# A change to a kernel

A Trainium2 kernel in raw Bass. Each change is traced through the code before it is run; then its result is given, and at the end why.

## The inputs

From the reference program:

~~~python
D_MODEL = 1024
BATCH = 1
SEQ = 512
DEPTH = 1
DEC_BATCH = 8
DEC_SEQ = 4
PAST_LEN = 2048
PAGE_SIZE = 128
HEAD_DIM = 64
N_MLSTM_HEADS = 8
N_NSA_HEADS = 8
N_KV_HEADS = 2
GQ = N_NSA_HEADS // N_KV_HEADS
MLSTM_W = N_MLSTM_HEADS * HEAD_DIM
NSA_W = N_NSA_HEADS * HEAD_DIM
MIX_WIDTH = MLSTM_W + NSA_W
KV_W = N_KV_HEADS * HEAD_DIM
MLSTM_CHUNK = 64
MLSTM_CONV = 4
CMP_BLOCK = 32
SEL_BLOCK = 64
SEL_TOPK = 16
WINDOW = 512
NSA_QBLOCK = 64
N_BUCKETS = 32
MAX_DISTANCE = 128
D_FF = 2688
FFN_CONV = 3
ALPHA = (2.0 * DEPTH) ** 0.25
BETA = (8.0 * DEPTH) ** -0.25
LN_EPS = 1e-5
IN_SIZES = (2 * MLSTM_W, MLSTM_W, MLSTM_W, N_MLSTM_HEADS, N_MLSTM_HEADS,
            NSA_W, KV_W, KV_W, KV_W, KV_W, KV_W, KV_W, 3 * N_NSA_HEADS)
IN_WIDTH = sum(IN_SIZES)
kernel_name = "hymba_mlstm_nsa_convffn_decode_step"
~~~

The reference program's inputs, by name, type and shape:

~~~text
x_prompt: float32 [1, 512, 1024]
x_sample: float32 [8, 4, 1024]
cache_nsa_kv: float32 [160, 128, 4, 2, 64]
cache_win_kv: float32 [8, 512, 2, 2, 64]
state_mlstm_c: float32 [8, 8, 64, 64]
state_mlstm_n: float32 [8, 8, 64]
state_mlstm_m: float32 [8, 8]
state_mlstm_conv: float32 [8, 3, 1024]
state_ffn_conv: float32 [8, 2, 5376]
page_table: int32 [8, 16]
w_in: float32 [1024, 3368]
b_in: float32 [3368]
mlstm_conv_w: float32 [4, 1024]
mlstm_conv_b: float32 [1024]
mlstm_norm_w: float32 [512]
nsa_pool_w: float32 [2, 32, 2]
rel_bias: float32 [32, 8]
w_out: float32 [1024, 1024]
ln1_w: float32 [1024]
ln1_b: float32 [1024]
w_up: float32 [1024, 5376]
b_up: float32 [5376]
ffn_conv_w: float32 [3, 5376]
ffn_conv_b: float32 [5376]
w_down: float32 [2688, 1024]
b_down: float32 [1024]
ln2_w: float32 [1024]
ln2_b: float32 [1024]
~~~

## The kernel

This version passes the check below. Parts that the changes do not touch are left out, as marked.

~~~python
import math
from contextlib import ExitStack
import numpy as np
import concourse.bass as bass
from concourse import mybir
F32 = mybir.dt.float32
F32R = mybir.dt.float32r
I32 = mybir.dt.int32
ALU = mybir.AluOpType
ACT = mybir.ActivationFunctionType
AX = mybir.AxisListType.X
D = 1024
KD = D // 128
T = 512
QT = T // 128
NB, TS = 8, 4
# ... lines 17 to 19 left out
NT = T + NS
HALF = T // 2
H, HD = 8, 64
# ... lines 23 to 36 left out
PAIRS, LAG = QT * 2 * GQ, 2
# ... lines 38 to 49 left out
Z_MQ, Z_MK, Z_MO, Z_MV = 11, 15, 19, 23
# ... lines 51 to 57 left out
COL, NCOL = table(("b_in", ZT), ("mconv_w", 32), ("mconv_b", 8), ("norm_w", 4), ("ln1_w", 8), ("ln1_b", 8),
                  ("b_up", UP), ("fconv_w", 3 * UP), ("fconv_b", UP), ("b_down", 8), ("ln2_w", 8), ("ln2_b", 8))
C128, NC128 = table(("ident", 128), ("causal", 128), ("avg", 128), ("ones", 128), ("hblk", 8), ("onehot", 580),
# ... lines 61 to 68 left out
def constants():
    f = np.float32
    p = np.arange(128)
    c = {"ident": np.eye(128), "causal": np.where(p[None, :] >= p[:, None], 0, NEG), "avg": np.full((128, 128), 1 / D),
# ... lines 73 to 146 left out
TURN = {b: n for n, b in enumerate(b for half in decode_halves() for b in score_sets_of(*half) + bundles_of(*half))}
BUNDLE = {b: n for n, b in enumerate(b for half in decode_halves() for b in bundles_of(*half))}
# ... lines 149 to 159 left out
def layer(nc, a):
    with ExitStack() as ctx:
# ... lines 162 to 165 left out
        def large(suffix, dt):
            return [(name + suffix, shape, dt) for name, shape in (
# ... lines 168 to 171 left out
                ("mixt", [128, KD, NT]),
# ... lines 173 to 176 left out
        xt, zt, wring, whi_f, mixt, arena = (sb(*t) for t in large("", F32))
# ... lines 178 to 196 left out
        var = sb("var", [128, 32])
        epsc = sb("epsc", [128, 1])
# ... lines 199 to 205 left out
        bank = [q4[i // 2][:, i % 2, :] for i in range(8)]
# ... lines 207 to 212 left out
        def vec(name, i, p0=0, p1=128):
            n = COL[name][0] + i
            return col[p0:p1, n:n + 1]
# ... lines 216 to 218 left out
        ident, causal, avg, ones = k128("ident"), k128("causal"), k128("avg"), k128("ones")
        tv = arena[:, 0:2080].rearrange("p (i h c) -> p i h c", i=QT, h=H)
        tk = arena[:, 2080:4640].rearrange("p (i c) -> p i c", i=QT + 1)
        tkv = arena[:, 4640:7200].rearrange("p (i k c) -> p i k c", i=QT + 1, k=4)
        tb = arena[:, 7200:11296].rearrange("p (h x) -> p h x", h=H)
        flat_mixt = mixt[:, :, :].rearrange("p k c -> p (k c)")
# ... lines 225 to 229 left out
        ctv = smem[:, 0:2048].rearrange("p (c n) -> p c n", c=4)
# ... lines 231 to 235 left out
        rows = mixt[0:40, 0:4, :].rearrange("p k c -> p (k c)")[:, 0:2048].rearrange("p (s c) -> p s c", s=2)
        hc = zt[:, Z_MV:Z_MV + 4, :].rearrange("p k c -> p (k c)")[:, 0:2048].rearrange("p (j h d) -> p j h d", j=4, h=H)
# ... lines 238 to 248 left out
        qm = flat_nq[:, 0:1152].rearrange("p (t b x) -> p t b x", t=4, b=NB)
# ... lines 250 to 279 left out
        s32 = flat_nq[0:32, 1152:1312]
# ... lines 281 to 306 left out
        xt_lo, mixt_lo, zt_lo = xt_r, mixt_r, zt_r
        arena_hi = wide(arena_r)
        mix_hi = [arena_r[:, n:n + 4 * NT].rearrange("p (k c) -> p k c", k=4) for n in (0, 4640)]
# ... lines 310 to 319 left out
        x_hi, x_lo, m_hi, m_lo = sem("x_hi"), sem("x_lo"), sem("m_hi"), sem("m_lo")
# ... lines 321 to 334 left out
        ml_st, ml_ce, ml_v, ml_cb, ml_n, ml_wv = (sem(n) for n in ("ml_st", "ml_ce", "ml_v", "ml_cb", "ml_n", "ml_wv"))
        ml_sd, ml_hn, ml_t, ml_mx = (sem(n) for n in ("ml_sd", "ml_hn", "ml_t", "ml_mx"))
        sd_in, sd_pe, sd_dve, sd_x, sd_e, sd_at = (sem(n) for n in ("sd_in", "sd_pe", "sd_dve", "sd_x", "sd_e", "sd_at"))
        sd_int, sd_iv, sd_hn, sd_vx, sd_u, sd_cn = (sem(n) for n in ("sd_int", "sd_iv", "sd_hn", "sd_vx", "sd_u", "sd_cn"))
        sd_end, sd_qz, sd_qm, sd_sc, sd_cm = (sem(n) for n in ("sd_end", "sd_qz", "sd_qm", "sd_sc", "sd_cm"))
# ... lines 340 to 387 left out
        def bc(ap, n):
            return ap.unsqueeze(len(ap.shape)).broadcast_to(list(ap.shape) + [n])
# ... lines 390 to 393 left out
        def high(eng, out, src):
            return eng.activation(out, src, ACT.Copy)
        def low(eng, out, src, hi):
            return eng.tensor_tensor(out, src, hi.bitcast(F32), ALU.subtract)
        def split_hi(act, i):
# ... lines 399 to 402 left out
            high(act, whi[:, i % 2, 0:w], wring[:, i % RING, 0:w]).then_inc(w_hi, 1)
        def split_lo(dve, i):
            dve.wait_ge(w_hi, i + 1)
            w = ITEMS[i][2]
            low(dve, wring_r[:, i % RING, 0:w], wring[:, i % RING, 0:w],
# ... lines 408 to 484 left out
        def _(sp):
# ... lines 486 to 510 left out
            for n in range(ZT):
# ... lines 512 to 518 left out
                if n == Z_MO + 1:
# ... lines 520 to 528 left out
            sp.dma_start(ctv, a["ct"]).then_inc(sd_in, 16)
            sp.dma_start(ntv, a["nt"]).then_inc(sd_in, 16)
# ... lines 531 to 533 left out
            sp.wait_ge(np_mx, QT)
            sp.dma_start(n0, a["n0"]).then_inc(sd_in, 16)
            sp.wait_ge(ml_ce, QT)
            sp.dma_start(a["out_c_p"], carried[:, QT % 2]).then_inc(st_cp, 16)
            sp.wait_ge(ml_mx, 4)
# ... lines 539 to 542 left out
            sp.dma_start(a["out_m_s"], s32[:, 24:32]).then_inc(stored, 16)
# ... lines 544 to 548 left out
            sp.dma_start(a["out_c_s"], ctv).then_inc(st_cs, 16)
# ... lines 550 to 568 left out
        def _(pool):
# ... lines 570 to 588 left out
            for s in range(2):
                pool.tensor_copy(by_block(rows[0:8, s]).rearrange("p (q t) c -> p q t c", q=2),
                                 bc(by_head(ident[0:8, 0:8]), 128)).then_inc(ml_rc, 1)
            pool.wait_ge(ml_rc, 2)
            def masked_rows(c):
# ... lines 594 to 596 left out
                pool.tensor_tensor(by_block(rows[32:40, c % 2]).rearrange("p (q t) c -> p q t c", q=2),
                                   gm_neg[:, 128 * c:128 * c + 128].unsqueeze(1).unsqueeze(1).broadcast_to([8, 2, 4, 128]),
                                   bc(by_head(ident[32:40, 32:40]), 128), ALU.mult).then_inc(ml_r, 1)
# ... lines 600 to 607 left out
            pool.wait_ge(tok_k_ev, 2 * (QT + 1))
            pool.wait_ge(stored, 16 * 3)
            for i in range(QT):
                pool.wait_ge(tok_v_ev, i + 1)
                pool.tensor_tensor(wv[:, i, :, :], tv[:, i, :, :], bc(emp[:, 64 + 8 * i:72 + 8 * i], HD + 1),
# ... lines 613 to 616 left out
            pool.memset(qm, 0.0).then_inc(sd_qz, 1)
            pool.wait_ge(sd_sc, 2)
            pool.wait_ge(sd_in, 48)
            pool.wait_ge(sd_int, 2)
            for t in range(4):
                c3 = ctv[:, t, :].rearrange("p (b e) -> p b e", b=NB)
                pool.tensor_tensor(c3, c3, bc(scb[:, 8 * t:8 * t + 8], HD), ALU.mult).then_inc(sd_cm, 1)
# ... lines 624 to 632 left out
        def _(act):
            def link(ins):
                step(act, "act", ins)
            act.dma_start(col[:, :], a["cols"]).then_inc(consts, 16)
            def x_high(k):
                act.wait_ge(xin[k // 2], 16)
                high(act, arena_hi[:, k, :], xt[:, k, :]).then_inc(x_hi, 1)
# ... lines 640 to 651 left out
            def conv_rows(m):
# ... lines 653 to 660 left out
                act.activation(u[:, 3:515].rearrange("p (c t) -> p c t", c=2), q4[n % 2][:, :, 0:HALF],
                               ACT.Identity, bias=vec("b_in", n))
                act.activation(us[:, :, 3:7], q4[n % 2][:, 1, HALF:HALF + NS].rearrange("p (b t) -> p b t", b=NB),
                               ACT.Identity, bias=vec("b_in", n)).then_inc(z_act, 1)
            def sigmoid_rows(n):
                if n == Z_G:
                    dst, src, b = gsig[:, :], q4[n % 2][G_N:G_N + 24], vec("b_in", n, G_N, G_N + 24)
                else:
                    dst, src, b = zt[:, n, :], q4[n % 2], vec("b_in", n)
                act.activation(dst[:, 0:T].rearrange("p (c t) -> p c t", c=2), src[:, :, 0:HALF],
                               ACT.Sigmoid, bias=b)
                act.activation(dst[:, T:NT], src[:, 1, HALF:HALF + NS], ACT.Sigmoid, bias=b).then_inc(z_act, 1)
# ... lines 673 to 704 left out
            def window_exp(g):
                act.wait_ge(nw_x, g + 1)
                act.activation(sw, sw, ACT.Exp, bias=st[:, 0:1], accum_out=st[:, 1:2]).then_inc(nw_e, 1)
            def cmp_exp_d(p):
                act.wait_ge(nc_x, p + 1)
                act.activation(pc, pc, ACT.Exp, bias=st[:, 4:5], accum_out=st[:, 5:6]).then_inc(nc_e, 1)
# ... lines 711 to 714 left out
            def selected_exp(p):
                act.wait_ge(ns_x, p + 1)
                act.activation(score[:, p, :], score[:, p, :], ACT.Exp, bias=st[:, 8:9],
# ... lines 718 to 758 left out
            for n in range(ZT):
# ... lines 760 to 764 left out
                for _, half in steps[0:1]:
                    decode_half(*half)
                if n == Z_G:
                    act.wait_ge(consts, NCONST)
                if n == Z_G or Z_MO <= n < Z_MO + 4:
# ... lines 770 to 772 left out
                for _, half in steps[1:2]:
                    decode_half(*half)
                if Z_MQ < n <= Z_MQ + 8:
                    silu(n - Z_MQ - 1)
                if n == 1:
                    act.wait_ge(g_pre, 1)
                    link(act.activation(lnb[:, :], gf, ACT.Abs))
                    link(act.activation(lnb[:, :], lnb[:, :], ACT.Exp, scale=-1.0))
                    act.activation(lnb[:, :], lnb[:, :], ACT.Ln, bias=1.0).then_inc(g_ln, 1)
# ... lines 782 to 784 left out
                if n == 4:
# ... lines 786 to 788 left out
                    act.activation(emp[:, 0:32], gcol[:, 32:64], ACT.Exp, scale=-1.0)
                    act.activation(emp[:, 64:160], emp[:, 64:160], ACT.Exp).then_inc(g_em, 1)
                for _, half in steps[2:]:
                    decode_half(*half)
            def token_columns(i):
                n = 128 if i < QT else NS
                act.wait_ge(tok_t, 3 * i + 2)
                act.activation(tk[0:n, i, :], bank[3][0:n, :], ACT.Copy, scale=QS).then_inc(tok_k_ev, 1)
# ... lines 797 to 807 left out
            def probs(m):
                w, slot = 128 * (m // 8) + 128, m % 3
                act.wait_ge(np_x, m + 1)
                for g in range(NG):
                    v = pb[:, slot, g, 0:w]
                    act.activation(v, v, ACT.Exp, bias=mxs[:, 4 + slot, g:g + 1],
# ... lines 814 to 819 left out
                    act.wait_ge(np_t, NG * m + g + 1)
                    act.activation(ptb[:, m % 2, g, 0:w], bank[4 + g][:, 0:w], ACT.Copy).then_inc(np_te, 1)
            for m in range(PAIRS + LAG):
                i, c = m // 8, m % 8
                if m < 2:
                    for n in ((0, 1, 2), (3, 4))[m]:
                        token_columns(n)
                if m == 2:
                    act.wait_ge(np_kv, 1)
                    act.activation(kcp, bank[6][:, 0:16], ACT.Copy).then_inc(np_kvs, 1)
                if 2 < m < 4 * QT + 2 and m % 4 == 3:
                    act.wait_ge(ml_x, (m - 3) // 4 + 1)
                    act.activation(wx, wx, ACT.Exp).then_inc(ml_w, 1)
                if m >= LAG:
                    probs_t(m - LAG)
                if m < PAIRS:
                    probs(m)
                if m < PAIRS and c == 5:
# ... lines 838 to 845 stand in the diff
            for i in range(2):
                split_hi(act, I_OUT + i)
            act.wait_ge(sd_x, 1)
            act.activation(gmk, gmk, ACT.Exp)
            act.wait_ge(sd_x, 2)
            act.activation(s32[:, 64:96], s32[:, 32:64], ACT.Exp).then_inc(sd_e, 1)
            act.wait_ge(sd_pe, 5)
            act.activation(at_sb, bank[4][0:32, 0:256], ACT.Copy).then_inc(sd_at, 1)
# ... lines 854 to 861 stand in the diff
                shift = norm_rows[n][0]
                act.activation(shift[:, 0:T].rearrange("p (c t) -> p c t", c=2), q4[2][:, :, 0:HALF], ACT.Copy, scale=float(KD))
                act.activation(shift[:, T:NT], q4[2][:, 1, HALF:HALF + NS], ACT.Copy, scale=float(KD)).then_inc(ln_act, 1)
            def squared(base, m):
                act.wait_ge(ln_d, shifted_rows(base // KD, m))
                if m >= 2:
                    act.wait_ge(ln_a, (KD - 1) * (base // KD) + m - 1)
                act.activation(norm_rows[base // KD][2 if m == 0 else 3], xt[:, m, :], ACT.Square).then_inc(ln_q, 1)
            def raw_high(m):
                act.activation(raw_hi[:, m, 0:NT], xt[:, m, :], ACT.Identity, scale=vec("ln1_w", m)).then_inc(rw_hi, 1)
            def root(n):
                act.wait_ge(ln_dve, 2 * n + 1)
                act.activation(tok5[:, :], tok5[:, :], ACT.Sqrt, bias=epsc[:, :]).then_inc(ln_act, 1)
            for m in range(KD):
                if m == 1:
                    shifted(0)
                    squared(0, 0)
                    raw_high(0)
                    high(act, raw_hi[:, :, NT], col[:, COL["ln1_w"][0]:COL["ln1_w"][0] + KD])
                    high(act, raw_hi[:, :, NT + 1], col[:, COL["ln1_b"][0]:COL["ln1_b"][0] + KD]).then_inc(rw_hi, 1)
# ... lines 882 to 892 left out
            def gated_hi(i):
                act.wait_ge(f_done, i + 1)
                high(act, f_hi_of(i), zt[:, i, :]).then_inc(f_hi, 1)
            for n in range(UP):
# ... lines 897 to 914 left out
                act.activation(u[:, 2:514], t[:, 0:T], ACT.Identity, bias=b, scale=-1.0)
                act.activation(us[:, :, 2:6], t[:, T:NT].rearrange("p (b t) -> p b t", b=NB), ACT.Identity,
                               bias=b, scale=-1.0).then_inc(f_u, 1)
                act.wait_ge(f_u, n + 1)
                act.activation(tf[:, n % 4, 0:560], u[:, 0:560], ACT.Identity, bias=vec("fconv_b", n),
                               scale=vec("fconv_w", n)).then_inc(f_one, 1)
# ... lines 921 to 941 left out
            act.activation(s4[:, 0:1], epsc[:, :], ACT.Sqrt)
            root(1)
            for m in range(KD):
                act.wait_ge(ln_u, m + 1)
                act.activation(xt[:, m, :], xt[:, m, :], ACT.Identity, bias=vec("ln2_b", m),
                               scale=vec("ln2_w", m)).then_inc(ln_y, 1)
        @block.vector
        def _(dve):
            def link(ins):
                step(dve, "dve", ins)
            def x_low(k):
                dve.wait_ge(x_hi, k + 1)
                low(dve, xt_lo[:, k, :], xt[:, k, :], arena_hi[:, k, :]).then_inc(x_lo, 1)
# ... lines 955 to 960 left out
            dve.memset(epsc[:, :], EPS)
            def rows_conv(m):
# ... lines 963 to 966 left out
                link(dve.tensor_scalar(t, u[:, 0:568], vec("mconv_w", m), vec("mconv_b", m), ALU.mult, ALU.add))
                for j in range(1, 3):
                    link(dve.scalar_tensor_tensor(out=t, in0=u[:, j:568 + j], scalar=vec("mconv_w", 8 * j + m),
# ... lines 970 to 973 left out
                dve.scalar_tensor_tensor(out=t, in0=u[:, 3:571], scalar=vec("mconv_w", 24 + m),
                                         in1=t, op0=ALU.mult, op1=ALU.add).then_inc(conv_done, 1)
            def rows_out(n):
                dve.wait_ge(w_used, n + 1)
                s2 = QS if Z_NQ <= n < Z_NQ + 4 else 1.0
                dve.tensor_scalar(zt[:, n, 0:T].rearrange("p (c t) -> p c t", c=2), q4[n % 2][:, :, 0:HALF],
                                  vec("b_in", n), s2, ALU.add, ALU.mult)
                dve.tensor_scalar(zt[:, n, T:NT], q4[n % 2][:, 1, HALF:HALF + NS], vec("b_in", n), s2,
                                  ALU.add, ALU.mult).then_inc(z_dve, 1)
            def gates_in():
                dve.wait_ge(w_used, Z_G + 1)
                dve.wait_ge(gl_set, 2)
                for dst, p in ((gi, G_I), (gf, G_F)):
                    src, b = q4[Z_G % 2][p:p + 8], vec("b_in", Z_G, p, p + 8)
# ... lines 988 to 999 left out
            def gate_maxima():
# ... lines 1001 to 1003 left out
                dve.tensor_tensor(ga[:, 512:544].rearrange("p (c h) -> p c h", h=H), bc(gm[:, 127:T:128], H),
                                  ident[0:8, 0:8].unsqueeze(1).broadcast_to([8, QT, H]), ALU.mult)
# ... lines 1006 to 1044 left out
            def gate_over_sum(g, k, c):
                link(dve.reciprocal(st[:, c + 2:c + 3], st[:, c + 1:c + 2]))
# ... lines 1047 to 1091 left out
            def select(p):
# ... lines 1093 to 1100 left out
                for u in range(QUADS):
                    s3 = score[:, p, 512 * u:512 * u + 512].rearrange("p (n c) -> p n c", n=8)
                    dve.tensor_tensor_reduce(out=s3, in0=s3, in1=bc(left[:, 8 * u:8 * u + 8], PAST // NBLK), scale=1.0,
# ... lines 1104 to 1151 left out
            for n in range(ZT):
                for _, half in HALVES[n]:
                    decode_half(*half)
# ... lines 1155 to 1173 left out
            def token_columns(i):
                dve.wait_ge(tok_t, 3 * i + 1)
                if i < QT:
# ... lines 1177 to 1179 left out
            def cmp_scores(i):
# ... lines 1181 to 1192 left out
                dve.tensor_tensor(v, v, bc(cmx, n), ALU.subtract).then_inc(np_cx, 1)
            def cmp_probs(i):
# ... lines 1195 to 1198 left out
                link(dve.reciprocal(gsc, den[:, 0:8]))
                link(dve.tensor_tensor(gsc, gsc, gcol[:, 96 + 24 * i:104 + 24 * i], ALU.mult))
                dve.tensor_tensor(v, v, bc(gsc, 4 * i + 4), ALU.mult).then_inc(np_cp, 1)
            def logits(m):
# ... lines 1203 to 1207 left out
                for g in range(NG):
                    ins = dve.tensor_tensor_reduce(out=pb[:, slot, g, 0:w], in0=bank[g][:, 0:w],
                                                   in1=tb[:, GQ * g + j, 384 - 128 * i:512], scale=1.0, scalar=-3e38,
# ... lines 1211 to 1213 left out
            def gated(m):
                i, k, j, slot = m // 8, m // 4 % 2, m % 4, m % 3
                dve.wait_ge(np_e, NG * m + 2)
                link(dve.reciprocal(dens[:, 4 + slot, :], dens[:, slot, :]))
# ... lines 1218 to 1221 left out
            def mixed(i):
                dve.wait_ge(np_pv, 8 * i + 8)
                dve.tensor_copy(mixt[:, 4:8, 128 * i:128 * i + 128],
# ... lines 1225 to 1232 left out
            def carry(c):
# ... lines 1234 to 1239 left out
                link(dve.tensor_tensor(comb, by_token_row(0, 260, 4), bc(by_head(emp[:, 96 + 8 * c:104 + 8 * c]), HD + 1),
                                       ALU.mult))
                link(dve.tensor_tensor(made, kept, bc(rescale[:, 4 * c:4 * c + 4].rearrange("p (b t) -> p b t", b=2), HD + 1),
# ... lines 1243 to 1249 left out
            def divided(c):
# ... lines 1251 to 1260 left out
                link(dve.reciprocal(r, d))
                hv = hc[:, c, :, :].rearrange("p (t q) d -> p q t d", q=2)
                ins = dve.tensor_tensor(hv, num[:, :, :, 0:HD], bc(r, HD), ALU.mult)
# ... lines 1264 to 1268 left out
            def centred_heads(c):
                hv, s8 = hc[:, c, :, :], s4[:, 0:8]
                link(dve.tensor_reduce(s8, hv, AX, ALU.add))
                link(dve.scalar_tensor_tensor(out=hv, in0=bc(s8, HD), scalar=-1.0 / HD, in1=hv,
                                              op0=ALU.mult, op1=ALU.add))
            def head_variance(c):
                link(dve.tensor_tensor(sq, hc[:, c, :, :], hc[:, c, :, :], ALU.mult))
                dve.tensor_reduce(var[:, 8 * c:8 * c + 8], sq, AX, ALU.add).then_inc(ml_n, 1)
# ... lines 1277 to 1283 left out
            for g in range(GROUPS):
                dve.tensor_copy(mixt[:, 4:8, T + 16 * g:T + 16 * g + 16], mixd[:, g])
            dve.wait_ge(prep, 3)
            dve.wait_ge(tb_in, 16)
            for m in range(PAIRS + 2):
                i, c = m // 8, m % 8
                if c == 3 and i >= 1:
                    mixed(i - 1)
                if m < PAIRS:
                    logits(m)
                if 1 <= m <= PAIRS:
                    gated(m - 1)
                if m < 2:
                    for n in ((0, 1, 2), (3, 4))[m]:
                        token_columns(n)
                if m == 2:
                    dve.wait_ge(np_kv, 1)
                    dve.tensor_tensor(vblk, bank[7][:, 0:HD].unsqueeze(1).broadcast_to([128, H, HD]),
                                      bc(k128("hblk"), HD), ALU.mult).then_inc(np_kvs, 1)
                if m < PAIRS and c == 4:
                    cmp_scores(i)
                if m < PAIRS and c == 6:
                    cmp_probs(i)
                if 2 <= m < 4 * QT + 2:
                    mlstm[(m - 2) % 4]((m - 2) // 4)
                if 6 <= m < 4 * QT + 6 and m % 4 == 2:
# ... lines 1310 to 1329 stand in the diff
            link(dve.tensor_tensor(G_, gcol[0:32, 72:80], F_, ALU.subtract))
            g3 = gd.rearrange("p (h s) -> p h s", h=H)
            w3 = gmk.rearrange("p (h s) -> p h s", h=H)
            dve.tensor_tensor(g3, bc(G_, 32), ident[0:32, 0:32].unsqueeze(1).broadcast_to([32, 8, 32]),
                              ALU.mult).then_inc(sd_dve, 1)
            dve.wait_ge(sd_pe, 2)
            link(dve.tensor_tensor(w3, bank[7][0:32, 64:320].rearrange("p (h s) -> p h s", h=H),
                                   k32("maskb").unsqueeze(1).broadcast_to([32, 8, 32]), ALU.add))
            link(dve.tensor_reduce(M_, w3, AX, ALU.max))
            dve.tensor_tensor(M_, M_, m0, ALU.max).then_inc(sd_dve, 1)
            dve.wait_ge(sd_dve, 2)
            dve.tensor_tensor(w3, w3, bc(M_, 32), ALU.subtract).then_inc(sd_x, 1)
            link(dve.tensor_tensor(MT, F_, M_, ALU.add))
            dve.tensor_tensor(X1, m0, M_, ALU.subtract)
            dve.tensor_scalar(XN, MT, -1.0, None, ALU.mult)
            dve.wait_ge(sd_pe, 4)
            dve.tensor_tensor(X3, G_, bank[7][0:32, 8:16], ALU.subtract)
            dve.tensor_tensor(X4, m0, bank[7][0:32, 8:16], ALU.subtract).then_inc(sd_x, 1)
            dve.wait_ge(sd_e, 1)
# ... lines 1349 to 1351 left out
            dve.tensor_tensor(gd[:, 0:64].rearrange("p (h b) -> p h b", h=H), bc(SCE, NB),
                              k32("selb").unsqueeze(1).broadcast_to([32, H, NB]), ALU.mult)
            dve.tensor_tensor(wvs.rearrange("p (h d) -> p h d", h=H), tvs.rearrange("p (h d) -> p h d", h=H),
                              bc(WKE, HD), ALU.mult)
            dve.tensor_tensor(wks.rearrange("p (h d) -> p h d", h=H), tk[0:32, QT, :].rearrange("p (h d) -> p h d", h=H),
                              bc(WKE, HD), ALU.mult).then_inc(sd_dve, 1)
            dve.wait_ge(sd_dve, 4)
            def expand(h):
                if h >= 4:
                    dve.wait_ge(sd_u, h - 3)
                dve.tensor_tensor(vexp[:, h % 4, :].rearrange("p (b e) -> p b e", b=NB),
                                  wvs[:, HD * h:HD * h + HD].unsqueeze(1).broadcast_to([32, NB, HD]),
                                  bc(k32("bm"), HD), ALU.mult).then_inc(sd_vx, 1)
            dve.tensor_reduce(DN, aa.rearrange("p (h s) -> p h s", h=H), AX, ALU.add)
            q8 = tmp[:, 0, :].rearrange("p (h b) -> p h b", h=H)
            link(dve.tensor_tensor(q8, bank[5][0:32, 256:320].rearrange("p (h b) -> p h b", h=H),
                                   k32("bm").unsqueeze(1).broadcast_to([32, 8, 8]), ALU.mult))
            link(dve.tensor_reduce(QN, q8, AX, ALU.add))
# ... lines 1370 to 1378 stand in the diff
                split_lo(dve, I_OUT + i)
            for c in range(2):
                dve.wait_ge(sd_int, c + 1)
                out = inter.rearrange("p (t c) d -> p c t d", c=2)[:, c]
                wi = WI.rearrange("p (t c) -> p c t", c=2)[:, c]
                dve.tensor_tensor(out, bank[2 + c][0:32, 0:256].rearrange("p (t d) -> p t d", t=4), bc(wi, HD),
                                  ALU.mult).then_inc(sd_iv, 1)
            dve.wait_ge(sd_iv, 2)
            dve.wait_ge(sd_pe, 6)
            link(dve.tensor_tensor(hcs, inter, bank[6][0:32, :].rearrange("p (h d) -> p h d", h=H), ALU.add))
            dve.wait_ge(sd_dve, 5)
            link(dve.tensor_scalar(T1, DN, -1.0, None, ALU.mult))
            link(dve.tensor_tensor(T1, T1, DN, ALU.max))
            link(dve.tensor_tensor(T1, T1, EM, ALU.max))
            link(dve.reciprocal(T1, T1))
            link(dve.tensor_tensor(hcs, hcs, bc(T1, HD), ALU.mult))
            link(dve.tensor_reduce(T1, hcs, AX, ALU.add))
            link(dve.scalar_tensor_tensor(out=hcs, in0=bc(T1, HD), scalar=-1.0 / HD, in1=hcs,
                                          op0=ALU.mult, op1=ALU.add))
            link(dve.tensor_tensor(sqs, hcs, hcs, ALU.mult))
            dve.tensor_reduce(VS, sqs, AX, ALU.add).then_inc(sd_hn, 1)
            dve.wait_ge(sd_pe, 7)
            for c in range(2):
                p = slice(64 * c, 64 * c + 64)
                dve.tensor_copy(scb[p].rearrange("p (t b) -> p t b", t=4),
                                bank[7][p, 320:384].rearrange("p (t c b) -> p c t b", t=4, c=2)[:, c]).then_inc(sd_sc, 1)
            link(dve.tensor_copy(sc8[:, :], bank[7][0:8, 384:392]))
            dve.wait_ge(sd_at, 2)
            link(dve.reciprocal(VS, VS))
            dve.tensor_tensor(hcs, hcs, bc(VS, HD), ALU.mult).then_inc(sd_hn, 1)
            dve.wait_ge(sd_pe, 9)
            for t in range(4):
                last = dve.scalar_tensor_tensor(out=mixt[:, t, T:NT], in0=bank[4][:, 32 * t:32 * t + 32],
# ... lines 1412 to 1419 stand in the diff
            n3 = n0.rearrange("p (h d) -> p h d", h=H)
            link(dve.tensor_tensor(n3, n3, bc(sc8[:, :], HD), ALU.mult))
            dve.wait_ge(sd_pe, 8)
            dve.tensor_tensor(n3, n3, bank[5][0:8, :].rearrange("p (h d) -> p h d", h=H), ALU.add).then_inc(sd_end, 1)
            def state_added(t):
                dve.wait_ge(sd_cm, t + 1)
                dve.wait_ge(sd_u, 2 * t + 2)
                dve.tensor_tensor(ctv[:, t, :], ctv[:, t, :], bank[6 + t % 2], ALU.add).then_inc(sd_cn, 1)
            def residual(base, m):
                t = xt[:, m, :]
                if base == 0:
                    if m == 0:
                        dve.wait_ge(xin2, 16 * KD)
                    else:
                        link(dve.scalar_tensor_tensor(out=t, in0=t, scalar=ALPHA, in1=norm_rows[0][0], op0=ALU.mult,
                                                      op1=ALU.subtract))
                else:
                    link(dve.tensor_tensor(t, raw_lo[:, m, 0:NT].bitcast(F32), raw_hi[:, m, 0:NT].bitcast(F32), ALU.add))
                    link(dve.tensor_tensor(t, t, rstd, ALU.mult))
                    link(dve.scalar_tensor_tensor(out=t, in0=mean, scalar=vec("ln1_w", m), in1=t, op0=ALU.mult,
                                                  op1=ALU.subtract))
                    link(dve.tensor_scalar(t, t, -ALPHA, var[:, m:m + 1], ALU.mult, ALU.add))
# ... lines 1442 to 1468 left out
            def raw_low(m):
                dve.wait_ge(rw_hi, m + 1 if m == 0 else m + 2)
                dve.scalar_tensor_tensor(out=raw_lo[:, m, 0:NT], in0=xt[:, m, :], scalar=vec("ln1_w", m),
                                         in1=raw_hi[:, m, 0:NT].bitcast(F32), op0=ALU.mult,
                                         op1=ALU.subtract).then_inc(rw_lo, 1)
            def variance(n):
                dve.wait_ge(ln_pe, pe_stat(n, "tokens"))
                link(dve.tensor_copy(var[:, 8:13], bank[6][:, 0:5]))
                link(dve.tensor_tensor(var[:, 8:13], var[:, 8:13], var[:, 8:13], ALU.mult))
                dve.tensor_tensor(tok5[:, :], bank[7][:, 0:5], var[:, 8:13], ALU.subtract).then_inc(ln_dve, 1)
            def inverse(n):
                dve.wait_ge(ln_act, act_stat(n, "root"))
                link(dve.reciprocal(tok5[:, :], tok5[:, :]))
                dg = scaled[0]
                dve.tensor_tensor(by_block(dg[:, 0:T]), ident.unsqueeze(1).broadcast_to([128, 4, 128]),
                                  bc(tok5[:, 0:4], 128), ALU.mult)
                dve.tensor_tensor(dg[:, T:NT], ident[:, 128 - NS:128], tok5[:, 4:5].broadcast_to([128, NS]),
                                  ALU.mult).then_inc(ln_dve, 1)
            for m in range(KD):
                if m == 1:
# ... lines 1489 to 1491 left out
                    for c, name in ((NT, "ln1_w"), (NT + 1, "ln1_b")):
                        low(dve, raw_lo[:, :, c], col[:, COL[name][0]:COL[name][0] + KD], raw_hi[:, :, c])
# ... lines 1494 to 1508 left out
            def gated_lo(i):
                dve.wait_ge(f_hi, i + 1)
                low(dve, zt_lo[:, i, :], zt[:, i, :], f_hi_of(i)).then_inc(f_lo, 1)
# ... lines 1512 to 1519 left out
            def scaled_rows(n):
# ... lines 1521 to 1527 left out
                dve.tensor_scalar(rowsum[:, n % 2:n % 2 + 1], p[:, 1, HALF + NS + 1:HALF + NS + 2], vec("b_up", n), None,
# ... lines 1529 to 1535 left out
            def convolved(n):
                dve.wait_ge(f_one, n + 1)
                u, t = uf[:, n % 4, :], tf[:, n % 4, 0:560]
                link(dve.scalar_tensor_tensor(out=t, in0=u[:, 1:561], scalar=vec("fconv_w", UP + n),
                                              in1=t, op0=ALU.mult, op1=ALU.add))
                dve.scalar_tensor_tensor(out=t, in0=u[:, 2:562], scalar=vec("fconv_w", 2 * UP + n),
# ... lines 1542 to 1557 left out
            dve.tensor_scalar(var[:, 0:8], col[:, COL["ln1_b"][0]:COL["ln1_b"][0] + KD], ALPHA, None, ALU.mult)
            link(dve.tensor_tensor(mean, mean, rstd, ALU.mult))
            link(dve.tensor_tensor(var[:, 0:8], var[:, 0:8], col[:, COL["b_down"][0]:COL["b_down"][0] + KD], ALU.add))
# ... lines 1561 to 1595 left out
        def _(pe):
# ... lines 1597 to 1639 left out
            def window_keys(g, i):
                t = bundle("keys", g, i)
                for w in range(2):
                    chunk = on_chip(g, i, w)
                    for k in range(2):
                        mm = pe.transpose(t[:, 256 * w + 128 * k:256 * w + 128 * k + 128], chunk[:, 128 * k:128 * k + 128],
                                          ident)
                mm.then_inc(nd_t, 1)
            def page_keys(g, i):
                t = bundle("keys", g, i)
                for k in range(4):
                    mm = pe.transpose(t[:, 128 * k:128 * k + 128], on_chip(g, i, k)[:, 256:384], ident)
                mm.then_inc(nd_t, 1)
            def compress(g, i):
# ... lines 1654 to 1656 left out
                for e in range(2):
                    for h in range(NG):
                        for k in range(4):
                            pg = pages[:, ring_item(g, i, k) % PAGE_RING, 128 * e + 64 * h:128 * e + 64 * h + 64]
                            mm = pe.matmul(bank[4][32 * k:32 * k + 32, 128 * s + 64 * e:128 * s + 64 * e + 64],
                                           wslide[:, e, h, 12 - 4 * u:44 - 4 * u], pg, start=(i == 0 and e == 0 and h == 0),
                                           stop=(u == QUADS - 1), skip_group_check=True)
# ... lines 1664 to 1678 left out
            def new_values():
                pe.wait_ge(z_dve, Z_WV)
                t = bundle("new_values")
                pe.transpose(t[0:32, 0:128], zt[:, Z_SV, T:NT], ident)
                pe.transpose(t[0:32, 128:256], zt[:, Z_WV, T:NT], ident).then_inc(nd_t, 1)
            def cmp_keys_t(p):
                t = bundle("cmp_keys", p)
                pe.wait_ge(nd_ce, p + 1)
                for s in range(SG):
                    mm = pe.transpose(t[:, 128 * s:128 * s + 128], craw[:, s].rearrange("p e c -> p (e c)"), ident)
# ... lines 1689 to 1696 left out
            def window_t(g, new):
                pe.wait_ge(nw_p, g + 1)
                t = bundle("window", g, new)
                if new:
                    mm = pe.transpose(t[0:32, 0:128], sw[:, 512:544], ident)
                else:
                    for k in range(4):
                        mm = pe.transpose(t[:, 128 * k:128 * k + 128], sw[:, 128 * k:128 * k + 128], ident)
                mm.then_inc(nd_t, 1)
            def output(s, probs, v, start=False, stop=False):
                return pe.matmul(bank[7][ROWS * s:ROWS * s + ROWS, 0:128], probs[:, ROWS * s:ROWS * s + ROWS], v,
                                 start=start, stop=stop, skip_group_check=True)
# ... lines 1709 to 1720 left out
            def importance_t(p):
# ... lines 1722 to 1725 left out
                pe.transpose(t[:, 128:256], pext, ident).then_inc(nd_t, 1)
# ... lines 1727 to 1730 left out
            def selected_t(p, k):
                pe.wait_ge(ns_p, 5 * p + k + 1)
                t = bundle("selected", p, k)
                if k < 4:
                    for c in range(4):
                        mm = pe.transpose(t[:, 128 * c:128 * c + 128], score[:, p, 512 * k + 128 * c:512 * k + 128 * c + 128],
                                          ident)
                else:
                    mm = pe.transpose(t[0:32, 0:128], score[:, p, PAST:SCW], ident)
# ... lines 1740 to 1752 left out
            def output_t(p):
                pe.wait_ge(nd_oc, p + 1)
                pe.transpose(bank[7][:, 128:256], osb, ident).then_inc(nd_o, 1)
# ... lines 1756 to 1807 left out
            for n in range(ZT):
# ... lines 1809 to 1819 left out
                def gates_turned():
                    pe.wait_ge(rel_sb, 1)
                    pe.wait_ge(g_rdy, 1)
                    for i in range(QT):
                        pe.transpose(b6[:, 8 * i:8 * i + 8], gi[:, 128 * i:128 * i + 128], ident[0:8, 0:8])
                        pe.transpose(b6[:, 32 + 8 * i:40 + 8 * i], lnb[:, 128 * i:128 * i + 128], ident[0:8, 0:8])
                        pe.transpose(b6[:, 248 + 8 * i:256 + 8 * i], gm[:, 128 * i:128 * i + 128], ident[0:8, 0:8])
                    pe.matmul(b6[:, 216:248], ones[0:8, :], ga[:, 512:544], start=True, stop=True)
                    pe.transpose(b6[0:32, 72:80], gi[:, T:NT], ident[0:8, 0:8])
                    pe.transpose(b6[0:32, 80:88], gf[:, T:NT], ident[0:8, 0:8])
                    pe.wait_ge(z_act, 1)
                    for i in range(QT + 1):
                        c = 128 if i < QT else NS
                        mm = pe.transpose(b6[0:c, 96 + 24 * i:120 + 24 * i], gsig[:, 128 * i:128 * i + c], ident[0:24, 0:24])
# ... lines 1834 to 1843 left out
                project(q4[n % 2], n, 1, by_k(arena_hi), by_k(xt_lo), KD, x_lo if n == 0 else None,
                        [(3, gates_turned, ())] if n == 4 else [(at, decode_half, half) for at, half in HALVES[n]])
# ... lines 1846 to 1851 left out
            def token_columns(i):
                n = 128 if i < QT else NS
                for b, tiles, free, at in ((2, range(Z_MV, Z_MV + 4), tok_v_ev, i),
# ... lines 1855 to 1858 left out
                    for c, t in enumerate(tiles):
                        mm = pe.transpose(bank[b][0:n, 128 * c:128 * c + 128], zt[:, t, 128 * i:128 * i + n], ident)
                    mm.then_inc(tok_t, 1)
            def cmp_keys_and_values():
                pe.wait_ge(tok_v_ev, QT + 1)
                pe.wait_ge(tok_k_ev, 2 * QT + 2)
                pe.wait_ge(g_col, 1)
                for i in range(QT):
                    for g in range(NG):
                        p = slice(64 * g, 64 * g + 64)
                        pe.matmul(b6[p, 4 * i:4 * i + 4], tkv[:, i, 0, p], wkey[:, g, :], start=True, stop=True)
                        mm = pe.matmul(b7[p, 0:HD], wrep[:, g, 16 - 4 * i:80 - 4 * i], tkv[:, i, 1, p], start=(i == 0), stop=(i == QT - 1))
# ... lines 1871 to 1884 left out
            def cmp_transposed(i):
                pe.wait_ge(np_cp, i + 1)
                pe.transpose(b7[:, 128:256], scp.rearrange("p h c -> p (h c)"), ident).then_inc(np_ct, 1)
            def output(i, h, v, probs, start=False, stop=False):
                p, j = slice(64 * (h // 4), 64 * (h // 4) + 64), h % 4
                return pe.matmul(bank[6][p, 128 * j:128 * j + 128], v, probs, start=start, stop=stop,
                                 skip_group_check=True)
# ... lines 1892 to 1906 left out
            def transposed(m):
                for g in range(NG):
# ... lines 1909 to 1911 left out
                    for kk in range(m // 8 + 1):
                        mm = pe.transpose(bank[4 + g][:, 128 * kk:128 * kk + 128],
                                          pb[:, m % 3, g, 128 * kk:128 * kk + 128], ident)
# ... lines 1915 to 1930 left out
            def exponents(c):
# ... lines 1932 to 1934 left out
                else:
                    pe.wait_ge(tok_v_ev, QT + 1)
                    pe.wait_ge(tok_k_ev, 2 * QT + 2)
# ... lines 1938 to 1951 left out
                    for t in range(4):
                        for q in range(2):
                            p = slice(64 * q, 64 * q + 64)
                            mm = pe.matmul(bank[2 + q][:, 65 * t:65 * t + 65], zt[p, Z_MQ + t, token_rows(c)],
                                           carried[p, c % 2, t, :], start=True, stop=True)
                mm.then_inc(ml_st, 1)
            def scores(c):
                pe.wait_ge(ml_ce, c + 1)
                for t in range(4):
                    for q in range(2):
                        p = slice(64 * q, 64 * q + 64)
                        mm = pe.matmul(bank[2 + q][:, 128 * t:128 * t + 128], zt[p, Z_MK + t, token_rows(c)],
                                       zt[p, Z_MQ + t, token_rows(c)], start=True, stop=True)
                mm.then_inc(ml_s, 1)
            def values(c):
                pe.wait_ge(ml_a, c + 1)
                for t in range(4):
                    for q in range(2):
# ... lines 1970 to 1975 stand in the diff
                if m < PAIRS:
                    scores_n(m)
                if m == 0:
                    for n in range(3):
                        token_columns(n)
                if m == 1:
                    for n in range(3, QT + 1):
                        token_columns(n)
# ... lines 1984 to 1989 stand in the diff
                    values_n(m - LAG - 1)
                if LAG <= m < PAIRS + LAG:
                    transposed(m - LAG)
                if m < PAIRS and c == 3:
                    cmp_scores(i)
# ... lines 1995 to 2013 stand in the diff
                if h == 1:
                    step(pe, "pe", mm)
                q = zt[half(h), Z_MQ + h // 2, T:NT]
# ... lines 2017 to 2038 stand in the diff
                               tvs[:, HD * h:HD * h + HD], start=True, stop=True)
            mm.then_inc(sd_pe, 1)
            pe.wait_ge(sd_dve, 4)
            pe.matmul(b7[:, 320:384], ones[0:32, :], gd[:, 0:64], start=True, stop=True)
            pe.matmul(b7[0:8, 384:392], k32("selb"), s32[:, 80:88], start=True, stop=True).then_inc(sd_pe, 1)
            pe.wait_ge(sd_dve, 5)
            pe.matmul(b5[0:8, :], k32("bm"), wks, start=True, stop=True).then_inc(sd_pe, 1)
            def state_update(h):
                t = h // 2
                pe.wait_ge(sd_vx, h + 1)
                if t >= 2:
                    pe.wait_ge(sd_cn, t - 1)
                pe.matmul(bank[6 + t % 2][half(h), :], tk[0:32, QT, HD * h:HD * h + HD], vexp[:, h % 4, :],
                          start=True, stop=True).then_inc(sd_u, 1)
            def decode_rows():
                pe.wait_ge(sd_hn, 2)
                for t in range(4):
                    mm = pe.transpose(b4[:, 32 * t:32 * t + 32], hcs[:, 2 * t:2 * t + 2, :].rearrange("p h d -> p (h d)"),
                                      ident[0:32, 0:32])
# ... lines 2058 to 2061 left out
            def token_means(src, out, first=True, last=True):
                for j, t in enumerate((0, 128, 256, 384, NT - 128)):
                    mm = pe.matmul(out[:, j:j + 1], src[:, t:t + 128], avg[:, 0:1], start=(first and j == 0), stop=last,
                                   skip_group_check=True)
# ... lines 2066 to 2078 left out
            def out_tile(m):
# ... lines 2080 to 2085 left out
                project(q4[m % 2], I_OUT + m, 1, lambda n: mix_hi[1 - n // 4][:, n % 4, :], lambda n: mixt_lo[:, (n + 4) % KD, :], KD, m_lo if m == 0 else None,
# ... lines 2087 to 2099 left out
            pe.wait_ge(ml_mx, 4)
# ... lines 2101 to 2227 left out
~~~

## The check

Each version is built for the chip and then run in the instruction-level simulator with its race detector on. The run must end, and the outputs must be finite and agree with the reference within bounds. A version can fail by a data race, a semaphore race, a deadlock, NaN or inf, wrong values, a read of memory that it has not written, or a refusal by the build. The simulator fills memory that was never written with NaN and refuses most reads of bytes that still belong to an earlier tile. The race detector takes semaphore waits and drains, with what follows from them, as order. Queue order serves between TensorE's matmuls and transposes, except in the row-tile case below; on another engine it does not order a compute instruction's write after an earlier compute instruction's read, whatever the distance. It also counts as data races, when nothing orders them, two engines on one PSUM bank and 32-partition quadrant, reads included; two matmuls from different row tiles of one tiling mode into one bank and quadrant; and two Pool instructions in which different Q7 cores both read or both write the same 16 partitions, the cores being counted from each operand's start partition. A wait on an engine's compute instruction covers its earlier compute instructions. Most reads of SBUF or PSUM bytes last written under another tensor's name are refused, padding included.

## Change 1, to the kernel above

~~~diff
--- before.py
+++ after.py
@@ -838,8 +838,12 @@
                     cmp_exp(i)
                 if m >= 8 and c == 0:
                     cmp_probs_t(i - 1)
-            act.wait_ge(ml_n, QT)
-            act.activation(var[:, :], var[:, :], ACT.Sqrt, bias=epsc[:, :], scale=1.0 / HD).then_inc(ml_sd, 1)
+                if m == 4 * QT + 4:
+                    act.wait_ge(ml_n, QT)
+                    act.activation(var[:, :], var[:, :], ACT.Sqrt, bias=epsc[:, :], scale=1.0 / HD).then_inc(ml_sd, 1)
+                if 0 <= m - 27 < 4:
+                    act.wait_ge(ml_mx, m - 26)
+                    high(act, mix_hi[0][:, m - 27, 0:T], mixt[:, m - 27, 0:T]).then_inc(m_hi, 1)
             act.wait_ge(np_mx, QT)
             for k in range(4):
                 high(act, mix_hi[1][:, k, :], mixt[:, 4 + k, :]).then_inc(m_hi, 1)
@@ -854,8 +858,7 @@
             act.wait_ge(sd_hn, 1)
             act.activation(s32[:, 120:128], s32[:, 120:128], ACT.Sqrt, bias=epsc[0:32, :], scale=1.0 / HD).then_inc(sd_at, 1)
             act.wait_ge(sd_end, 1)
-            for k in range(4):
-                high(act, mix_hi[0][:, k, :], mixt[:, k, :]).then_inc(m_hi, 1)
+            high(act, mix_hi[0][:, :, T:NT], mixt[:, 0:4, T:NT]).then_inc(m_hi, 1)
             def shifted(n):
                 act.wait_ge(ln_pe, pe_stat(n, "first"))
                 act.wait_ge(stored, 16 * 4)
@@ -1310,20 +1313,26 @@
                     centred_heads((m - 6) // 4)
                 if 6 <= m < 4 * QT + 6 and m % 4 == 3:
                     head_variance((m - 7) // 4)
+                c = m - 22
+                if c == 0:
+                    dve.wait_ge(ml_sd, 1)
+                    link(dve.reciprocal(var[:, :], var[:, :]))
+                if 0 <= c < QT:
+                    dve.tensor_tensor(hc[:, c, :, :], hc[:, c, :, :], bc(var[:, 8 * c:8 * c + 8], HD),
+                                      ALU.mult).then_inc(ml_hn, 1)
+                t = m - 27
+                if 0 <= t < 4:
+                    dve.wait_ge(ml_t, t + 1)
+                    dve.scalar_tensor_tensor(out=mixt[:, t, 0:T], in0=bank[2 + t % 2], scalar=vec("norm_w", t),
+                                             in1=zt[:, Z_MO + t, 0:T], op0=ALU.mult, op1=ALU.mult).then_inc(ml_mx, 1)
+            for n in range(4):
+                dve.wait_ge(m_hi, n + 1)
+                low(dve, mixt_lo[:, n, 0:T], mixt[:, n, 0:T], mix_hi[0][:, n, 0:T])
             mixed(QT - 1)
-            dve.wait_ge(ml_sd, 1)
-            link(dve.reciprocal(var[:, :], var[:, :]))
-            dve.tensor_tensor(hc[:, :, :, :].rearrange("p j h d -> p (j h) d"),
-                              hc[:, :, :, :].rearrange("p j h d -> p (j h) d"), bc(var[:, :], HD),
-                              ALU.mult).then_inc(ml_hn, 1)
-            for t in range(4):
-                dve.wait_ge(ml_t, t + 1)
-                dve.scalar_tensor_tensor(out=mixt[:, t, 0:T], in0=bank[t % 2], scalar=vec("norm_w", t),
-                                         in1=zt[:, Z_MO + t, 0:T], op0=ALU.mult, op1=ALU.mult).then_inc(ml_mx, 1)
-            s = lambda c: s32[:, 8 * c:8 * c + 8]
             dve.wait_ge(sd_qz, 1)
             dve.tensor_copy(qm[:, :, :, 0:TS], zt[:, Z_MQ:Z_MQ + 4, T:NT].rearrange("p t (b q) -> p t b q", b=NB)) \
                 .then_inc(sd_qm, 1)
+            s = lambda c: s32[:, 8 * c:8 * c + 8]
             F_, G_, M_, MT, X1, X3, X4, XN, WI, WKE, SCE, EM, DN, QN, T1, VS = (s(c) for c in range(16))
             dve.wait_ge(sd_pe, 1)
             link(dve.tensor_copy(F_, bank[7][0:32, 0:8]))
@@ -1370,9 +1379,8 @@
             link(dve.tensor_tensor(QN, QN, WI, ALU.mult))
             dve.tensor_tensor(DN, DN, QN, ALU.add).then_inc(sd_dve, 1)
             def mixed_low(n):
-                dve.wait_ge(m_hi, n + 1)
-                h, k = (1, n) if n < 4 else (0, n - 4)
-                low(dve, mixt_lo[:, 4 * h + k, :], mixt[:, 4 * h + k, :], mix_hi[h][:, k, :]).then_inc(m_lo, 1)
+                dve.wait_ge(m_hi, 4 + n + 1)
+                low(dve, mixt_lo[:, 4 + n, :], mixt[:, 4 + n, :], mix_hi[1][:, n, :]).then_inc(m_lo, 1)
             for n in range(4):
                 mixed_low(n)
             for i in range(2):
@@ -1412,8 +1420,8 @@
                                                 scalar=vec("norm_w", t), in1=zt[:, Z_MO + t, T:NT],
                                                 op0=ALU.mult, op1=ALU.mult)
             last.then_inc(sd_end, 1)
-            for n in range(4, KD):
-                mixed_low(n)
+            dve.wait_ge(m_hi, KD + 1)
+            low(dve, mixt_lo[:, 0:4, T:NT], mixt[:, 0:4, T:NT], mix_hi[0][:, :, T:NT]).then_inc(m_lo, 4)
             for h in range(4):
                 expand(h)
             dve.wait_ge(sd_in, 48)
@@ -1970,6 +1978,14 @@
                         mm = pe.matmul(bank[2 + q][:, 65 * t:65 * t + 65], wx[:, 512 * q + 128 * t:512 * q + 128 * t + 128],
                                        tv[:, c, 2 * t + q, :], start=True, stop=True)
                 mm.then_inc(ml_v, 1)
+            def turned_heads(t):
+                pe.wait_ge(ml_hn, QT)
+                if t >= 2:
+                    pe.wait_ge(ml_mx, t - 1)
+                for j in range(QT):
+                    mm = pe.transpose(bank[2 + t % 2][:, 128 * j:128 * j + 128],
+                                      hc[:, j, 2 * t:2 * t + 2, :].rearrange("p h d -> p (h d)"), ident)
+                mm.then_inc(ml_t, 1)
             mlstm = (exponents, states, scores, values)
             for m in range(PAIRS + LAG + 1):
                 i, c = m // 8, m % 8
@@ -1984,6 +2000,8 @@
                     cmp_keys_and_values()
                 if 2 <= m < 4 * QT + 2:
                     mlstm[(m - 2) % 4]((m - 2) // 4)
+                if 26 <= m < 30:
+                    turned_heads(m - 26)
                 if m >= 8 and c == 2:
                     cmp_values(i - 1)
                 if m >= LAG + 1:
@@ -1995,19 +2013,24 @@
                 if m < PAIRS and c == 7:
                     cmp_transposed(i)
             pe.wait_ge(np_mx, QT)
-            pe.wait_ge(ml_hn, 1)
-            for t in range(4):
-                if t >= 2:
-                    pe.wait_ge(ml_mx, t - 1)
-                for j in range(QT):
-                    mm = pe.transpose(bank[t % 2][:, 128 * j:128 * j + 128],
-                                      hc[:, j, 2 * t:2 * t + 2, :].rearrange("p h d -> p (h d)"), ident)
-                mm.then_inc(ml_t, 1)
             b7, b5, b4 = bank[7], bank[5], bank[4]
             half = lambda h: slice(64 * (h % 2), 64 * (h % 2) + 64)
+            def carried_values(t):
+                pe.wait_ge(sd_qm, 1)
+                pe.wait_ge(sd_in, 48)
+                for b in range(NB):
+                    for c in range(2):
+                        mm = pe.matmul(bank[2 + c][0:32, HD * t:HD * t + HD],
+                                       qm[half(c), t].rearrange("p b x -> p (b x)")[:, 32 * b:32 * b + 32],
+                                       ctv[half(c), t, HD * b:HD * b + HD], start=(t == 0 and b == 0),
+                                       stop=(b == NB - 1), skip_group_check=True)
+                        if t == 3 and b == NB - 1:
+                            mm.then_inc(sd_int, 1)
             pe.matmul(b7[0:32, 0:8], k32("trib"), gcol[0:32, 80:88], start=True, stop=True).then_inc(sd_pe, 1)
+            carried_values(0)
             pe.wait_ge(sd_dve, 1)
             pe.matmul(b7[0:32, 64:320], ones[0:32, 0:32], gd, start=True, stop=True).then_inc(sd_pe, 1)
+            carried_values(1)
             pe.wait_ge(ml_n, QT)
             pe.wait_ge(sd_in, 48)
             for h in (0, 2, 4, 6, 1, 3, 5, 7):
@@ -2017,22 +2040,14 @@
                 pe.matmul(b5[0:32, 32 * h:32 * h + 32], q, zt[half(h), Z_MK + h // 2, T:NT], start=True, stop=True)
                 mm = pe.matmul(b5[0:32, 256 + 8 * h:264 + 8 * h], q, ntv[half(h), h // 2, :], start=True, stop=True)
             mm.then_inc(sd_pe, 1)
+            carried_values(2)
             pe.wait_ge(sd_dve, 2)
             pe.matmul(b7[0:32, 8:16], k32("selend"), s32[:, 16:24], start=True, stop=True).then_inc(sd_pe, 1)
+            carried_values(3)
             pe.wait_ge(sd_dve, 3)
             for h in range(H):
                 mm = pe.transpose(b4[0:32, 32 * h:32 * h + 32], aa[:, 32 * h:32 * h + 32], ident[0:32, 0:32])
             mm.then_inc(sd_pe, 1)
-            pe.wait_ge(sd_qm, 1)
-            for t in range(4):
-                for b in range(NB):
-                    for c in range(2):
-                        mm = pe.matmul(bank[2 + c][0:32, HD * t:HD * t + HD],
-                                       qm[half(c), t].rearrange("p b x -> p (b x)")[:, 32 * b:32 * b + 32],
-                                       ctv[half(c), t, HD * b:HD * b + HD], start=(t == 0 and b == 0),
-                                       stop=(b == NB - 1), skip_group_check=True)
-                        if t == 3 and b == NB - 1:
-                            mm.then_inc(sd_int, 1)
             pe.wait_ge(sd_at, 1)
             for h in range(H):
                 mm = pe.matmul(b6[0:32, HD * h:HD * h + HD], at_sb[:, 32 * h:32 * h + 32],
~~~

### Trace

1. Hunks in order.
- ACT loop: the `var` Sqrt (`ml_sd`) moves to m = 4*QT+4 = 20. At m = 27..30 `high` writes `mix_hi[0][:, m-27, 0:T]` (`ml_mx`, `m_hi`).
- ACT tail: four full `high` calls become one over columns T:NT.
- DVE loop: reciprocal of `var` and four `hc` multiplies (`ml_hn`) at m = 22..25. Four `mixt` writes from banks 2/3 (`ml_t`, `ml_mx`) come at m = 27..30, and four `low` calls after the loop. The old block after `mixed(QT-1)` goes; `s` moves down.
- DVE `mixed_low`: only k = 4..7, waiting `m_hi` 4+n+1.
- DVE tail: one `low` over T:NT, `m_hi` KD+1, `m_lo` by 4.
- PE: `turned_heads` is added and called at m = 26..29 into banks 2/3. The old transposes into banks 0/1 go, with their `ml_hn` wait.
- PE: the qm×ctv matmuls become `carried_values(0..3)`, placed between the decode steps; the old block goes.

2. Trips. PAIRS = 4*2*4 = 32 and LAG = 2, so ACT runs m = 0..33, DVE 0..33 and PE 0..34. All new m values fall inside these ranges.

3. Variance chain. `head_variance((m - 7) // 4)` runs at m = 7, 11, 15, 19, so `ml_n` reaches 4 at DVE m = 19. ACT waits that at m = 20, after `probs(20)`, which needs logits from DVE m = 20 at the latest. DVE waits `ml_sd` only at m = 22. No cycle: ACT m = 20 needs DVE up to 20 and DVE 22 needs ACT 20. The reciprocal is linked before the multiplies read `var`. Earlier reads of `hc` in `head_variance` are linked through `sq`, so the in-place write is ordered after them.

4. Could the transposes and the DVE block each other? `turned_heads(0)` at PE m = 26 waits `ml_hn` 4, from DVE m = 25. DVE m = 25 needs `scores_n(25)` and ACT's `probs(24)`, both earlier. DVE m = 27 waits `ml_t` 1 from PE m = 26. `turned_heads(2)` at PE m = 28 waits `ml_mx` 1 from DVE m = 27, whose logits need PE m = 27. `turned_heads(3)` at PE m = 29 waits `ml_mx` 2 from DVE m = 28, and `scores_n(28)` precedes it on PE. DVE m = 30 waits `ml_t` 4 from PE m = 29. ACT m = 27 waits `ml_mx` 1 after its own `probs(27)`; DVE m = 27 needs only `probs(26)`. At m = 29 ACT's `cmp_exp(3)` precedes the wait for `ml_mx` 3, and DVE `cmp_probs(3)` at m = 30 comes later. `mixed(2)` at DVE m = 27 wants `np_pv` 24, from `values_n(23)` at PE m = 26. Every wait points backward.

5. Banks 2 and 3. The last printed mLSTM use is `values(3)` at PE m = 17, read by the DVE well before its m = 25, so `ml_hn` 4 covers those reads. Reuse for t = 2, 3 is closed by `ml_mx` t-1. The printed attention users sit in banks 0/1 (`bank[g]`), 4/5 (`bank[4 + g]`), 6 and 7. The destination of PE `cmp_scores` is left out; it stays open on paper.

6. `mixt[:, 0:4]` is now written in the loop. `rows` aliases partitions 0:40 of it, and its readers, by the printed naming, belong to the mLSTM exponents, last at PE m = 14. The DVE write waits `ml_t`, a later PE instruction, which covers them. `flat_mixt` may have other views that are not printed.

7. `mix_hi[0]` is arena columns 0:4*NT = 0:2176, and it is written from ACT m = 27 instead of after `sd_end`. These bytes hold `tv` (0:2080) and `tk[:, 0, 0:96]`. Their mLSTM readers end by PE m = 17, and ACT's `ml_mx` wait follows `ml_t`, so PE's reads are done. Pool's `wv` reads feed PE through `ml_wv`; that wait line is not printed. Decode rows `tk[0:32, QT]` sit at 4128:4640, outside. `tvs` is filled while `tv` and `tk[:, 0]` are live, so it cannot share their bytes. Whether scratch such as `inter` or `hcs` lies there is in left-out lines.

8. Counts. `m_hi`: 4 in the loop, 4 for `mix_hi[1]`, 1 tail, 9 in all. DVE waits n+1 = 1..4, then 5..8, then KD+1 = 9. Each increment comes from ACT in order. The old value 8 for the tail no longer suffices, and the diff uses 9. `m_lo` goes 1..4, then +4 to 8, matching the order k = 4..7 then 0..3 in `out_tile`. The 0:T lows carry no increment, but they are earlier DVE instructions than those that do. The step of 4 is unusual: the Trainium skill gives 1 for compute semaphores. It states this as a rule and mentions no build refusal, so a small doubt remains.

9. Names and tails. The `low` calls write `mixt_r` over 0:T; later reads of `mixt` in 0:4 touch only T:NT, freshly written under `mixt` by the decode step. ACT reads T:NT after `sd_end` 1, which sits on the last of the four writes. DVE's `low` waits 9, after ACT's read. All operands are SBUF fp32 or float32r with matching [128, 4, 32] shapes.

10. `carried_values`. It needs `sd_qm` 1 and `sd_in` 48. DVE raises `sd_qm` before it waits `sd_pe` 1, and PE raises `sd_pe` 1 before the first call anyway. `sd_in` 48 needs the n0 load, which SP starts after `np_mx` QT, already past on PE. That wait formerly stood just after `sd_dve` 1; SP's printed waits use nothing from there.

11. Accumulation flags. start is set at t = 0, b = 0 only, once in bank 2 and once in bank 3. As the Trainium skill's PSUM page says, this clears the bits of that bank and quadrant; the first matmul of each later t then overwrites its own 64 columns. The matmuls now between the calls go to banks 7 and 5, so no other start reaches banks 2 or 3. Row tile 0 always goes to bank 2 and row tile 64 to bank 3, so no two row tiles meet in one bank. DVE's earlier reads of these banks precede `np_mx` QT, which PE waited. `sd_int` gets its two increments at t = 3, b = 7, and its DVE and Pool readers wait as before.

12. SP's `ml_mx` 4 now fires earlier than `np_mx`, but SP waits `np_mx` QT first, so the same DVE progress is reached. In the DVE loop `c = m - 22` overwrites `c` only after its last use in the trip.

13. Weighing. No printed line gives a fault. The riskiest new access is ACT's write of arena 0:2176 inside the loop, closed by `act.wait_ge(ml_mx, m - 26)` behind `ml_t` from PE. Remaining doubt lies in unprinted aliases of that arena range and the increment by 4. A pass is expected.

Verdict before the run: it passes the check (chance of passing: 77 in 100).

### Result

The version passed the check. It also gave the right result on a Trainium2 chip.

## Why change 1 passed

A near version deadlocked:

~~~text
DeadlockException: Deadlock detected!
simulate(): machine quiescent with 44 timeline(s) still parked — deadlock:
  core 0 I-11621: parked on SemWait { wait: SyncWait { sync_type: semaphore, id: 184, ant_name: Some("np_x"), wait_mode: sem_ge_imm, wait_value: Some(24), wait_reg: None }, receive_overhead_ns: 29 }
  core 0 I-2205: parked on SemWait { wait: SyncWait { sync_type: semaphore, id: 196, ant_name: Some("np_mx"), wait_mode: sem_ge_imm, wait_value: Some(4), wait_reg: None }, receive_overhead_ns: 0 }
[cut]
~~~

From that version to this one:

~~~diff
--- before.py
+++ after.py
@@ -839,6 +839,10 @@
                 if m >= 8 and c == 0:
                     cmp_probs_t(i - 1)
-            act.wait_ge(ml_n, QT)
-            act.activation(var[:, :], var[:, :], ACT.Sqrt, bias=epsc[:, :], scale=1.0 / HD).then_inc(ml_sd, 1)
+                if m == 4 * QT + 4:
+                    act.wait_ge(ml_n, QT)
+                    act.activation(var[:, :], var[:, :], ACT.Sqrt, bias=epsc[:, :], scale=1.0 / HD).then_inc(ml_sd, 1)
+                if 0 <= m - 27 < 4:
+                    act.wait_ge(ml_mx, m - 26)
+                    high(act, mix_hi[0][:, m - 27, 0:T], mixt[:, m - 27, 0:T]).then_inc(m_hi, 1)
             act.wait_ge(np_mx, QT)
             for k in range(4):
~~~

The change makes DVE wait inside its own loop: at m = 22, `dve.wait_ge(ml_sd, 1)`. That holds only because ACT now raises `ml_sd` inside its loop, under `if m == 4 * QT + 4:`, which is m = 20. Its `act.wait_ge(ml_n, QT)` needs `head_variance(3)`, run at DVE m = 19. So DVE 22 needs ACT 20, and ACT 20 needs nothing from DVE later than `logits(20)`.

The near version keeps the Sqrt after ACT's loop. There DVE stops at m = 22, after `logits(22)`, so `logits(23)` is never issued. ACT's `probs(23)` waits `np_x` for m + 1 = 24, which is the value in the message, and it never reaches the Sqrt. The wait for `np_mx` 4 hangs behind this, because `mixed(QT - 1)` comes after DVE's loop. The message gives no engine names; `probs(23)` is the printed wait for `np_x` with the value 24, but PE's `scores_n` is left out and may wait for the same `logits(23)`.

The same lines close a second cycle (not run). Without the in-loop `high` calls, DVE's `dve.wait_ge(m_hi, n + 1)` before `mixed(QT - 1)` would need increments that ACT makes only after `np_mx` QT. The rule, a wait whose increment sits behind it in a cycle, follows from the code; the message confirms it.

The trace in hindsight. The forecast was right. Step 3 decided it: "ACT m = 20 needs DVE up to 20 and DVE 22 needs ACT 20" is the order that the near version lacks. Steps 4 and 8 close the `ml_mx` and `m_hi` waits. Step 10 has one slip: the `sd_in` wait "formerly stood just after `sd_dve` 1"; it still stands there, behind a matmul and `pe.wait_ge(ml_n, QT)`. The result settles the increment of `m_lo` by 4, which this build and run took. It also settles, for this check, the doubts resting on left-out lines: the bank of `cmp_scores` in step 5, other `mixt` views in step 6, and the arena aliases and `tvs` placement in step 7, the last being a guess.

To carry over. When a wait is moved into one engine's software-pipelined loop, check that the matching increment is issued at a point that needs nothing behind the wait.
